# A change to a kernel

A Trainium2 kernel in Tile for eight cores. Each change is traced through the code before it is run; then its result is given, and at the end why.

## The inputs

From the reference program:

~~~python
D_MODEL = 1024
BATCH = 1
SEQ = 512
DEPTH = 2
N_MIXERS = 2
N_ATT_LAYERS = (DEPTH + 1) // 2
N_HGRN_LAYERS = DEPTH // 2
FOX_HEADS = 16
FOX_HEAD_DIM = D_MODEL // FOX_HEADS
FOX_Q_BLOCK = 128
HGRN_EXPAND = 128
HGRN_HEADS = D_MODEL // HGRN_EXPAND
HGRN_DK = HGRN_EXPAND
HGRN_DV = D_MODEL // HGRN_HEADS
HGRN_CHUNK = 64
FFN_DIM = 2816
CONV_WIDTH = 3
RMS_EPS = 1e-6
kernel_name = "fox_hgrn2_convffn_hybrid"
_first_inputs = setup_float32
_narrow_inputs = setup_float32
_drawn_inputs = setup_float32
def setup_float32(seed: int = 0) -> dict:
    key = jax.random.key(0)
    ks = jax.random.split(key, 16)
    D, F = D_MODEL, FFN_DIM
    nrm = lambda k, shape, s: jax.random.normal(k, shape, jnp.float32) * s
    return {
        "x": nrm(ks[0], (BATCH, SEQ, D), 1.0),
        "att_norm_g": 1.0 + nrm(ks[1], (N_ATT_LAYERS, D), 0.02),
        "att_w_in": nrm(ks[2], (N_ATT_LAYERS, D, 3 * D + FOX_HEADS), D ** -0.5),
        "att_b_f": 3.0 + nrm(ks[3], (N_ATT_LAYERS, FOX_HEADS), 0.5),
        "att_w_out": nrm(ks[4], (N_ATT_LAYERS, D, D), D ** -0.5),
        "hgrn_norm_g": 1.0 + nrm(ks[5], (N_HGRN_LAYERS, D), 0.02),
        "hgrn_w_in": nrm(ks[6], (N_HGRN_LAYERS, D, 4 * D), D ** -0.5),
        "hgrn_lb_logits": nrm(ks[7], (DEPTH, D), 0.1),
        "hgrn_onorm_g": 1.0 + nrm(ks[8], (N_HGRN_LAYERS, D), 0.02),
        "hgrn_w_out": nrm(ks[9], (N_HGRN_LAYERS, D, D), D ** -0.5),
        "ffn_norm_g": 1.0 + nrm(ks[10], (DEPTH, D), 0.02),
        "ffn_w_up": nrm(ks[11], (DEPTH, D, 2 * F), D ** -0.5),
        "ffn_conv_w": nrm(ks[12], (DEPTH, CONV_WIDTH, 2 * F), CONV_WIDTH ** -0.5),
        "ffn_conv_b": nrm(ks[13], (DEPTH, 2 * F), 0.02),
        "ffn_w_down": nrm(ks[14], (DEPTH, F, D), F ** -0.5),
        "final_norm_g": 1.0 + nrm(ks[15], (D,), 0.02),
    }
def setup_float32(seed=0):
    import zlib
    import numpy as np
    out = dict(_first_inputs(seed))
    spreads = {}
    factors = {}
    for name, (base, spread) in spreads.items():
        noise = np.random.default_rng([zlib.crc32(name.encode()), seed]).standard_normal(out[name].shape)
        drawn = base * np.exp(spread * noise) if base else spread * noise
        out[name] = __import__('jax').numpy.asarray(drawn.astype(out[name].dtype))
    for name, factor in factors.items():
        out[name] = (out[name] * factor).astype(out[name].dtype)
    return out
def setup_float32(seed=0):
    out = dict(_narrow_inputs(seed))
    wider = {'att_norm_g': 4.7,
     'hgrn_norm_g': 4.32,
     'hgrn_lb_logits': 9.69,
     'hgrn_onorm_g': 7.0,
     'ffn_norm_g': 3.04,
     'final_norm_g': 3.22}
    for name, times in wider.items():
        mean = out[name].mean()
        out[name] = (mean + times * (out[name] - mean)).astype(out[name].dtype)
    return out
def setup_float32(seed=0):
    import zlib
    import numpy as np
    out = dict(_drawn_inputs(seed))
    spreads = {}
    factors = {}
    for name, (base, spread) in spreads.items():
        noise = np.random.default_rng([zlib.crc32(name.encode()), seed]).standard_normal(out[name].shape)
        drawn = base * np.exp(spread * noise) if base else spread * noise
        out[name] = __import__('jax').numpy.asarray(drawn.astype(out[name].dtype))
    for name, factor in factors.items():
        out[name] = (out[name] * factor).astype(out[name].dtype)
    return out
def setup_inputs():
    return {k: jnp.asarray(v).astype(jnp.bfloat16) for k, v in setup_float32(0).items()}
~~~

## The kernel

This version passes the check below.

~~~python
import contextlib
import numpy as np
import ml_dtypes
import concourse.bass as bass
import concourse.tile as tile
from concourse import mybir
BF = mybir.dt.bfloat16
F32 = mybir.dt.float32
I32 = mybir.dt.int32
AF = mybir.ActivationFunctionType
OP = mybir.AluOpType
AX = mybir.AxisListType
C8 = ("core_a", "core_b", "hbm")
GROUPS = [list(range(8))]
S, D, KT = 512, 1024, 8
NB = 4
FF = 352
MW = (128, 128, 96)
EPS = 1e-6
def input_shard_spec():
    return {
        "att_w_out": (None, None, C8),
        "hgrn_w_out": (None, None, C8),
        "ffn_w_down": (None, None, C8),
        "hgrn_norm_g": (None, C8),
        "hgrn_onorm_g": (None, C8),
        "ffn_norm_g": (None, C8),
        "final_norm_g": (C8,),
        "hgrn_lb_logits": (None, C8),
        "att_b_f": (None, C8),
    }
def _consts():
    i = np.arange(128)
    tri = (i[:, None] <= i[None, :]).astype(np.float32)
    m2 = np.concatenate([tri, np.ones((128, 384), np.float32)], 1)
    neg = np.where(i[None, :] <= i[:, None], 0.0, -1e30).astype(np.float32)
    hm = np.zeros((128, 128), np.float32)
    sub = (i[:64, None] <= i[None, :64]).astype(np.float32)
    hm[0:64, 0:64] = sub
    hm[0:64, 64:128] = 1.0
    hm[64:128, 64:128] = sub
    ident = np.eye(128, dtype=np.float32)
    c = np.concatenate([ident, neg, hm, m2], 1)
    return c.astype(ml_dtypes.bfloat16)
def kernel(tc: tile.TileContext, ins: dict, outs: list) -> None:
    nc = tc.nc
    V, A, G, T = nc.vector, nc.scalar, nc.gpsimd, nc.tensor
    out = outs[0]
    cnp = _consts()
    cdram = nc.inline_tensor(cnp, name="constmat")
    pid = nc.sync.partition_id()
    with tc.sbuf_pool(name="w", bufs=1) as wp, tc.sbuf_pool(name="act", bufs=1) as ap_, \
            tc.sbuf_pool(name="tmp", bufs=3) as tp, tc.psum_pool(name="ps", bufs=8) as pp, \
            contextlib.ExitStack() as early_scope, contextlib.ExitStack() as late_scope:
        ep = early_scope.enter_context(tc.sbuf_pool(name="early", bufs=1))
        lp = None
        def ps(shape=(128, 512), dt=F32, name="ps"):
            return pp.tile(list(shape), dt, name=name, tag="ps")
        def wt(shape, dt=BF, name=None):
            return wp.tile(list(shape), dt, name=name)
        def at(shape, dt=BF, name=None):
            return ap_.tile(list(shape), dt, name=name)
        cst = wt([128, 896], name="cst")
        x = ins["x"]
        xt = [ep.tile([128, D], BF, name=f"xt{b}") for b in range(NB)]
        nc.sync.dma_start(out=xt[0][:], in_=x[0, 0:128, :])
        nc.sync.dma_start(out=cst[:], in_=cdram[:, :])
        ident, neg, hmask, m2 = cst[:, 0:128], cst[:, 128:256], cst[:, 256:384], cst[:, 384:896]
        wvf = wt([128, KT, 130], name="wvf")
        wqk = wt([128, KT, 256], name="wqk")
        aw = ins["att_w_in"][0, :, :].rearrange("(k p) c -> p k c", p=128)
        vr = wt([8, 128], name="vr")
        nc.sync.dma_start(out=vr[:], in_=ins["att_norm_g"][0, :].rearrange("(k p) -> k p", p=128))
        nc.sync.dma_start(out=wvf[:, :, 0:128], in_=aw[:, :, bass.ds(pid * 128 + 2048, 128)])
        with nc.allow_non_contiguous_dma(reason="two gate columns"):
            nc.sync.dma_start(out=wvf[:, :, 128:130], in_=aw[:, :, bass.ds(pid * 2 + 3072, 2)])
        for b in range(1, NB):
            nc.sync.dma_start(out=xt[b][:], in_=x[0, b * 128:(b + 1) * 128, :])
        nc.sync.dma_start(out=wqk[:, :, 0:128], in_=aw[:, :, bass.ds(pid * 128, 128)])
        nc.sync.dma_start(out=wqk[:, :, 128:256], in_=aw[:, :, bass.ds(pid * 128 + 1024, 128)])
        bfr = wt([1, 2], name="bfr")
        nc.sync.dma_start(out=bfr[:], in_=ins["att_b_f"][0:1, :])
        wo = wt([128, KT, 128], name="wo")
        nc.sync.dma_start(out=wo[:], in_=ins["att_w_out"][0, :, :].rearrange("(k p) c -> p k c", p=128))
        xs = at([128, NB, 128], name="xs")
        nc.sync.dma_start(out=xs[:], in_=x[0, :, :].rearrange("(b p) d -> p b d", p=128)[:, :, bass.ds(pid * 128, 128)])
        gr = wt([1, 640], name="gr")
        nc.sync.dma_start(out=gr[:, 0:256], in_=ins["ffn_norm_g"][:, :].flatten().rearrange("(o d) -> o d", o=1))
        nc.sync.dma_start(out=gr[:, 256:384], in_=ins["hgrn_norm_g"][0:1, :])
        nc.sync.dma_start(out=gr[:, 384:512], in_=ins["hgrn_onorm_g"][0:1, :])
        nc.sync.dma_start(out=gr[:, 512:640], in_=ins["final_norm_g"][:].rearrange("(o d) -> o d", o=1))
        lbr = wt([2, 128], name="lbr")
        nc.sync.dma_start(out=lbr[:], in_=ins["hgrn_lb_logits"][:, :])
        cvr = wt([8, 2, FF], name="cvr")
        nc.sync.dma_start(out=cvr[0:6, :, :], in_=ins["ffn_conv_w"][:, :, :].rearrange("l j (h f) -> (l j) h f", h=2)[:, :, bass.ds(pid * FF, FF)])
        nc.sync.dma_start(out=cvr[6:8, :, :], in_=ins["ffn_conv_b"][:, :].rearrange("l (h f) -> l h f", h=2)[:, :, bass.ds(pid * FF, FF)])
        wup, wdn = [], []
        def load_ffn(l):
            u = wt([128, KT, 2, FF], name=f"wup{l}")
            src = ins["ffn_w_up"][l, :, :].rearrange("(k p) (h f) -> p k h f", p=128, h=2)
            for h in range(2):
                nc.sync.dma_start(out=u[:, :, h, :], in_=src[:, :, h, bass.ds(pid * FF, FF)])
            d = wt([128, 3, KT, 128], name=f"wdn{l}")
            dsrc = ins["ffn_w_down"][l, :, :].rearrange("(r f) c -> f r c", f=FF)
            for m in range(3):
                nc.sync.dma_start(out=d[0:MW[m], m, :, :], in_=dsrc[m * 128:m * 128 + MW[m], :, :])
            wup.append(u)
            wdn.append(d)
        load_ffn(0)
        whg = wt([128, KT, 4, 128], name="whg")
        hsrc = ins["hgrn_w_in"][0, :, :].rearrange("(k p) (j c) -> p k j c", p=128, j=4)
        for j in range(4):
            nc.sync.dma_start(out=whg[:, :, j, :], in_=hsrc[:, :, j, bass.ds(pid * 128, 128)])
        who = wt([128, KT, 128], name="who")
        nc.sync.dma_start(out=who[:], in_=ins["hgrn_w_out"][0, :, :].rearrange("(k p) c -> p k c", p=128))
        load_ffn(1)
        oT = [at([128, KT, S], name=f"oT{i}") for i in range(2)]
        hF = [at([128, KT, S + 2], name=f"hF{i}") for i in range(2)]
        hH = at([128, KT, S], name="hH")
        hid = [at([128, 3, KT, S], name=f"hid{i}") for i in range(2)]
        stt = [at([128, NB, KT], F32, name=f"stt{i}") for i in range(5)]
        fin = at([128, NB, KT, 128], name="fin")
        hT = ep.tile([128, KT, S], BF, name="hT")
        xr = at([128, NB, 128], F32, name="xr")
        ones1 = wt([1, 128], name="ones1")
        V.memset(ones1[:], 1.0)
        for t in hF:
            V.memset(t[:, :, 0:2], 0.0)
        crow = ep.tile([128, S], BF, name="crow")
        sel = wt([128, 2, 128], name="sel")
        G.memset(sel[:], 0.0)
        nhl = ep.tile([128, 2, NB, 128], BF, name="nhl")
        G.memset(nhl[:], 0.0)
        for h in range(2):
            G.memset(sel[64 * h:64 * h + 64, h, :], 1.0)
        tiny = wt([128, 64], F32, name="tiny")
        G.memset(tiny[:], 1e-30)
        abd = [wt([128, 128], name=f"abd{i}") for i in range(2)]
        for t in abd:
            G.memset(t[:], 0.0)
        gA = wt([128, KT], name="gA")
        p = ps([128, KT], BF)
        T.transpose(p[:], vr[:], ident[0:8, 0:8])
        V.tensor_copy(gA[:], p[:])
        gB = wt([128, 640], name="gB")
        lbT = wt([128, 2], F32, name="lbT")
        ha, hb, hna = (wt([128, 1], F32, name=n) for n in ("ha", "hb", "hna"))
        cv = wt([128, 3, 2, 8], F32, name="cv")
        def prep():
            for i in range(2):
                p = ps([128, 320])
                T.matmul(p[:], ones1[:], gr[:, i * 320:(i + 1) * 320], start=True, stop=True)
                A.copy(gB[:, i * 320:(i + 1) * 320], p[:])
            p = ps([128, 2], BF)
            T.transpose(p[:], lbr[:], ident[0:2, 0:2])
            V.tensor_copy(lbT[:], p[:])
            V.tensor_tensor(lbT[:, 0:1], lbT[:, 1:2], lbT[:, 0:1], OP.subtract)
            A.activation(lbT[:, 1:2], lbT[:, 0:1], AF.Tanh, scale=0.5)
            V.tensor_scalar(ha[:], lbT[:, 1:2], -0.25, 0.25, OP.mult, OP.add)
            V.tensor_scalar(hna[:], lbT[:, 1:2], 0.25, -0.25, OP.mult, OP.add)
            V.tensor_scalar(hb[:], lbT[:, 1:2], 0.25, 0.75, OP.mult, OP.add)
            p = ps([128, 3, 2, 8], BF)
            for m in range(3):
                for h in range(2):
                    T.transpose(p[0:MW[m], m, h, :], cvr[:, h, m * 128:m * 128 + MW[m]], ident[0:8, 0:8])
            A.copy(cv[:, 0:2, :, :], p[:, 0:2, :, :])
            A.copy(cv[0:96, 2, :, :], p[0:96, 2, :, :])
        def rsqrt(ss, scale, n=1):
            xe = tp.tile([128, n], F32, name="rq_x")
            V.tensor_scalar(xe[:], ss, scale, EPS, OP.mult, OP.add)
            y = tp.tile([128, n], F32, name="rq_y")
            V.tensor_scalar(y[:].bitcast(I32), xe[:].bitcast(I32), -0.5, 1597463007.0, OP.mult, OP.add)
            t = tp.tile([128, n], F32, name="rq_t")
            for _ in range(3):
                V.scalar_tensor_tensor(t[:], y[:], y[:, 0:1], xe[:], OP.mult, OP.mult)
                V.tensor_scalar(t[:], t[:], -0.5, 1.5, OP.mult, OP.add)
                V.tensor_tensor(y[:], t[:], y[:], OP.mult)
            return y
        nsem = 64
        with tc.collective(replica_groups=GROUPS, sems=nsem,
                           shared_outs=[t[:] for t in (*oT, *hF, hH, *hid, *stt, fin)]) as cc:
            sems = list(cc.sems)
            def bcast(dst, src):
                s = sems.pop(0)
                inc = cc.remote_dma_broadcast_einops(dst, src, remote_sem=s, repeat="R p f -> S p R f")
                cc.wait_inc(s, inc, acquire=[dst])
            def s0(b):
                ss = tp.tile([128, 1], F32, name="ss0")
                xn = ep.tile([128, D], BF, name="xn", bufs=2)
                junk = xn
                if b % 2 == 0:
                    A.activation(junk[:], xt[b][:], AF.Square, accum_out=ss[:])
                else:
                    V.scalar_tensor_tensor(junk[:], xt[b][:], 1.0, xt[b][:], OP.mult, OP.mult, accum_out=ss[:])
                y = rsqrt(ss[:], 1.0 / D)
                V.tensor_scalar(xn[:], xt[b][:], y[:, 0:1], None, OP.mult)
                p = ps([128, KT, 128], BF)
                for k in range(KT):
                    T.transpose(p[:, k, :], xn[:, k * 128:(k + 1) * 128], ident)
                V.tensor_tensor(hT[:, :, b * 128:(b + 1) * 128], p[:], gA[:].unsqueeze(2).broadcast_to([128, KT, 128]), OP.mult)
            vtok = ep.tile([128, NB, 128], BF, name="vtok")
            nl = ep.tile([128, NB, 2], F32, name="nl")
            qT = ep.tile([128, S], BF, name="qT")
            kz = [ep.tile([128, S], BF, name=f"kz{h}") for h in range(2)]
            for h in range(2):
                G.memset(kz[h][64 - 64 * h:128 - 64 * h, :], 0.0)
            def vproj(b):
                p = ps([128, 130])
                for k in range(KT):
                    T.matmul(p[:], hT[:, k, b * 128:(b + 1) * 128], wvf[:, k, :], start=(k == 0), stop=False, skip_group_check=True)
                T.matmul(p[:, 128:130], ones1[:], bfr[:], start=False, stop=True, skip_group_check=True)
                V.tensor_copy(nl[:, b, :], p[:, 128:130])
                A.copy(vtok[:, b, :], p[:, 0:128])
            def qkproj(c):
                t0 = c * 256
                for j in range(2):
                    p = ps([128, 256])
                    for k in range(KT):
                        T.matmul(p[:], wqk[:, k, j * 128:(j + 1) * 128], hT[:, k, t0:t0 + 256], start=(k == 0), stop=(k == KT - 1))
                    if j == 0:
                        A.mul(qT[:, t0:t0 + 256], p[:], 0.125)
                    else:
                        A.copy(kz[0][0:64, t0:t0 + 256], p[0:64, :])
                        V.tensor_copy(kz[1][64:128, t0:t0 + 256], p[64:128, :])
            def gates():
                nls = ep.tile([128, NB * 2], F32, name="nls")
                A.activation(nls[:], nl[:].rearrange("p b h -> p (b h)"), AF.Softplus, scale=-1.0)
                n3 = nls[:].rearrange("p (b h) -> p b h", h=2)
                for h in range(2):
                    for o in (64 * h, 64 * h + 32):
                        V.tensor_copy(nhl[:, 0, :, o:o + 1], n3[:, :, h:h + 1])
                        V.tensor_tensor(nhl[:, 1, :, o:o + 1], n3[:, :, h:h + 1], nhl[:, 0, :, o:o + 1], OP.subtract)
                p = ps([128, S])
                for b in range(NB):
                    for i in range(2):
                        T.matmul(p[:, b * 128:S], nhl[:, i, b, :], m2[:, 0:S - b * 128], start=(b == 0 and i == 0), stop=(b == NB - 1 and i == 1), skip_group_check=True)
                V.tensor_copy(crow[:], p[:])
                for o in (32, 96):
                    V.tensor_tensor(crow[o:o + 1, :], p[o:o + 1, :], crow[o:o + 1, :], OP.subtract)
            def attn(b):
                n = (b + 1) * 128
                tb = slice(b * 128, (b + 1) * 128)
                po = ps([128, 128], name="po")
                for h in range(2):
                    hs = slice(64 * h, 64 * h + 64)
                    p = ps([128, n], name="psS")
                    T.matmul(p[:], qT[:, tb], kz[h][:, 0:n], start=True, stop=False, skip_group_check=True)
                    T.matmul(p[:], sel[:, h, :], crow[:, 0:n], start=False, stop=False, skip_group_check=True)
                    T.matmul(p[:, tb], ident, neg, start=False, stop=True, skip_group_check=True)
                    nm = tp.tile([128, 1], F32, name="nm")
                    V.tensor_reduce(nm[:], p[:], AX.X, OP.max, negate=True)
                    pe = ep.tile([128, S], BF, name="pexp", bufs=3)
                    sm = tp.tile([128, 1], F32, name="sm")
                    A.activation(pe[:, 0:n], p[:], AF.Exp, bias=nm[:], accum_out=sm[:])
                    rs = tp.tile([128, 1], F32, name="rs")
                    V.reciprocal(rs[:], sm[:])
                    dg = tp.tile([128, 128], BF, name="dg")
                    V.tensor_scalar(dg[:], ident, rs[:], None, OP.mult)
                    pt = ps([128, n], name="psT")
                    for j in range(b + 1):
                        T.matmul(pt[:, j * 128:(j + 1) * 128], pe[:, j * 128:(j + 1) * 128], dg[:], start=True, stop=True, skip_group_check=True)
                    pts = ep.tile([128, S], BF, name="pts", bufs=3)
                    (A.copy if h == 0 else V.tensor_copy)(pts[:, 0:n], pt[:])
                    for j in range(b + 1):
                        T.matmul(po[hs, :], vtok[:, j, hs], pts[:, j * 128:(j + 1) * 128], start=(j == 0), stop=(j == b))
                ob = tp.tile([128, 128], BF, name="ob")
                A.copy(ob[:], po[:])
                bcast(oT[0][:, :, tb], ob[:])
            def resid(b, si, p, xin):
                V.tensor_tensor(xr[:, b, :], p, xin, OP.add)
                st = tp.tile([128, 1], F32, name="st")
                junk = tp.tile([128, 128], BF, name="junk2")
                A.activation(junk[:], xr[:, b, :], AF.Square, accum_out=st[:])
                bcast(stt[si][:, b, :].unsqueeze(2), st[:])
            def norm(b, si, gi):
                ss = tp.tile([128, 1], F32, name="ssn")
                V.tensor_reduce(ss[:], stt[si][:, b, :], AX.X, OP.add)
                y = rsqrt(ss[:], 1.0 / D)
                h = tp.tile([128, 128], BF, name="hn")
                V.scalar_tensor_tensor(h[:], xr[:, b, :], y[:, 0:1], gB[:, gi * 128:(gi + 1) * 128], OP.mult, OP.mult)
                return h
            def norm_send(b, si, gi, dst, off):
                h = norm(b, si, gi)
                p = ps([128, 128], BF)
                T.transpose(p[:], h[:], ident)
                hs = tp.tile([128, 128], BF, name="hs")
                A.copy(hs[:], p[:])
                bcast(dst[:, :, off + b * 128:off + (b + 1) * 128], hs[:])
            def oproj(b, i, w, si):
                p = ps([128, 128])
                for r in range(KT):
                    T.matmul(p[:], oT[i][:, r, b * 128:(b + 1) * 128], w[:, r, :], start=(r == 0), stop=(r == KT - 1))
                resid(b, si, p[:], xs[:, b, :] if i == 0 else xr[:, b, :])
            def ffn_up(c, l):
                L = 256
                t0 = c * L
                for m in range(3):
                    mw = MW[m]
                    ys = []
                    for h in range(2):
                        p = ps([128, L + 2], name="psU")
                        for k in range(KT):
                            T.matmul(p[0:mw, :], wup[l][:, k, h, m * 128:m * 128 + mw], hF[l][:, k, t0:t0 + L + 2], start=(k == 0), stop=(k == KT - 1))
                        w = lambda j: cv[0:mw, m, h, l * 3 + j:l * 3 + j + 1]
                        y = lp.tile([128, L], F32, name=f"y{h}")
                        A.activation(y[0:mw, :], p[0:mw, 2:L + 2], AF.Identity, scale=w(2), bias=cv[0:mw, m, h, 6 + l:7 + l])
                        y1 = lp.tile([128, L], F32, name=f"yb{h}")
                        V.scalar_tensor_tensor(y1[0:mw, :], p[0:mw, 1:L + 1], w(1), y[0:mw, :], OP.mult, OP.add)
                        y2 = lp.tile([128, L], BF, name=f"yc{h}")
                        V.scalar_tensor_tensor(y2[0:mw, :], p[0:mw, 0:L], w(0), y1[0:mw, :], OP.mult, OP.add)
                        ys.append(y2)
                    sg = lp.tile([128, L], BF, name="sg")
                    A.activation(sg[0:mw, :], ys[0][0:mw, :], AF.Silu)
                    hd = lp.tile([128, L], BF, name="hd")
                    V.tensor_tensor(hd[0:mw, :], sg[0:mw, :], ys[1][0:mw, :], OP.mult)
                    bcast(hid[l][0:mw, m, :, t0:t0 + L], hd[0:mw, :])
            def ffn_down(b, l, si):
                p = ps([128, 128])
                n = 0
                for m in range(3):
                    mw = MW[m]
                    for r in range(KT):
                        T.matmul(p[:], hid[l][0:mw, m, r, b * 128:(b + 1) * 128], wdn[l][0:mw, m, r, :], start=(n == 0), stop=(n == 23))
                        n += 1
                resid(b, si, p[:], xr[:, b, :])
            def hg_tok(b):
                p = ps([128, 256])
                for k in range(KT):
                    T.matmul(p[:], hH[:, k, b * 128:(b + 1) * 128], whg[:, k, 2:4, :], start=(k == 0), stop=(k == KT - 1))
                A.copy(itok[:, b, :], p[:, 0:128])
                sg = lp.tile([128, 128], BF, name="sgh")
                A.activation(sg[:], p[:, 128:256], AF.Silu)
                G.tensor_tensor(sgt[:, b, :], sg[:], gB[:, 384:512], OP.mult)
            def hg_proj(c):
                L = 256
                t0 = c * L
                pq, pf = ps([128, L]), ps([128, L])
                for j, p in ((1, pf), (0, pq)):
                    for k in range(KT):
                        T.matmul(p[:], whg[:, k, j, :], hH[:, k, t0:t0 + L], start=(k == 0), stop=(k == KT - 1))
                th = lp.tile([128, L], F32, name="th")
                A.activation(th[:], pf[:], AF.Tanh, scale=0.5)
                sq = lp.tile([128, L], F32, name="sqh")
                A.activation(sq[:], pq[:], AF.Silu)
                f = lp.tile([128, L], F32, name="fh")
                V.tensor_scalar(f[:], th[:], ha[:], hb[:], OP.mult, OP.add)
                for s in range(4):
                    o = t0 + s * 64
                    V.tensor_tensor_scan(Pc[:, o:o + 64], f[:, s * 64:s * 64 + 64], tiny[:], 1.0, OP.mult, OP.max)
                kk = lp.tile([128, L], F32, name="kk")
                V.tensor_scalar(kk[:], th[:], hna[:], ha[:], OP.mult, OP.add)
                rp = lp.tile([128, L], F32, name="rp")
                V.reciprocal(rp[:], Pc[:, t0:t0 + L])
                V.tensor_tensor(ki[:, t0:t0 + L], kk[:], rp[:], OP.mult)
                V.tensor_tensor(qd[:, t0:t0 + L], sq[:], Pc[:, t0:t0 + L], OP.mult)
            def hg_core(b):
                o = b * 128
                P0, P1 = Pc[:, o + 63:o + 64], Pc[:, o + 127:o + 128]
                k0 = tp.tile([128, 64], BF, name="k0")
                V.tensor_scalar(k0[:], ki[:, o:o + 64], P0, None, OP.mult)
                p = ps([128, 128], name="psA")
                T.matmul(p[0:64, 0:64], ki[:, o:o + 64], qd[:, o:o + 64], start=True, stop=True, skip_group_check=True)
                T.matmul(p[0:64, 64:128], k0[:], qd[:, o + 64:o + 128], start=True, stop=True, skip_group_check=True)
                T.matmul(p[64:128, 64:128], ki[:, o + 64:o + 128], qd[:, o + 64:o + 128], start=True, stop=True, skip_group_check=True)
                ab = abd[b % 2]
                V.scalar_tensor_tensor(ab[0:64, :], p[0:64, :], 3e38, hmask[0:64, :], OP.min, OP.mult)
                V.scalar_tensor_tensor(ab[64:128, 64:128], p[64:128, 64:128], 3e38, hmask[64:128, 64:128], OP.min, OP.mult)
                po = ps([128, 128], name="po")
                T.matmul(po[:], ab[:], itok[:, b, :], start=True, stop=(b == 0))
                if b > 0:
                    q2 = tp.tile([128, 128], BF, name="q2")
                    V.tensor_copy(q2[:, 0:64], qd[:, o:o + 64])
                    V.tensor_scalar(q2[:, 64:128], qd[:, o + 64:o + 128], P0, None, OP.mult)
                    T.matmul(po[:], q2[:], S16[b - 1][:], start=False, stop=True)
                if b < NB - 1:
                    ks = tp.tile([128, 128], BF, name="ks")
                    V.tensor_scalar(ks[:, 0:64], k0[:], P1, None, OP.mult)
                    V.tensor_scalar(ks[:, 64:128], ki[:, o + 64:o + 128], P1, None, OP.mult)
                    pk = ps([128, 128], BF, name="pk")
                    T.transpose(pk[:], ks[:], ident)
                    kst = tp.tile([128, 128], BF, name="kst")
                    A.copy(kst[:], pk[:])
                    pu = ps([128, 128], name="pu")
                    T.matmul(pu[:], kst[:], itok[:, b, :], start=True, stop=True)
                    if b == 0:
                        V.tensor_copy(S32[0][:], pu[:])
                    else:
                        dc = tp.tile([128, 1], F32, name="dc")
                        V.tensor_tensor(dc[:], P0, P1, OP.mult)
                        V.scalar_tensor_tensor(S32[b][:], S32[b - 1][:], dc[:], pu[:], OP.mult, OP.add)
                    A.copy(S16[b][:], S32[b][:])
                so = tp.tile([128, 1], F32, name="so")
                junk = tp.tile([128, 128], BF, name="junk2")
                A.activation(junk[:], po[:], AF.Square, accum_out=so[:])
                y = rsqrt(so[:], 1.0 / 128)
                og = tp.tile([128, 128], BF, name="og")
                V.scalar_tensor_tensor(og[:], po[:], y[:, 0:1], sgt[:, b, :], OP.mult, OP.mult)
                pg = ps([128, 128], BF, name="pg")
                T.transpose(pg[:], og[:], ident)
                ob = tp.tile([128, 128], BF, name="ob")
                A.copy(ob[:], pg[:])
                bcast(oT[1][:, :, o:o + 128], ob[:])
            def finish(b):
                h = norm(b, 4 - 1, 4)
                bcast(fin[:, b, :, :], h[:])
                nc.sync.dma_start(out=out[0, b * 128:(b + 1) * 128, :], in_=fin[:, b, :, :].rearrange("p r d -> p (r d)"))
            def res_norm(stat, nrm):
                stat(0)
                for b in range(NB):
                    if b + 1 < NB:
                        stat(b + 1)
                    nrm(b)
            for b in range(NB):
                s0(b)
                vproj(b)
                if b % 2:
                    qkproj(b // 2)
            gates()
            prep()
            for b in range(NB):
                attn(b)
            res_norm(lambda b: oproj(b, 0, wo, 0), lambda b: norm_send(b, 0, 0, hF[0], 2))
            early_scope.close()
            lp = late_scope.enter_context(tc.sbuf_pool(name="late", bufs=2, reuse_waits="tile"))
            for c in range(2):
                ffn_up(c, 0)
            res_norm(lambda b: ffn_down(b, 0, 1), lambda b: norm_send(b, 1, 2, hH, 0))
            lt = lambda shape, dt, name: lp.tile(shape, dt, name=name, bufs=1)
            qd, ki = lt([128, S], BF, "qd"), lt([128, S], BF, "ki")
            Pc = lt([128, S], F32, "Pc")
            itok, sgt = lt([128, NB, 128], BF, "itok"), lt([128, NB, 128], BF, "sgt")
            S32 = [lt([128, 128], F32, f"S32_{i}") for i in range(NB)]
            S16 = [lt([128, 128], BF, f"S16_{i}") for i in range(NB)]
            for c in range(2):
                hg_proj(c)
                for b in (2 * c, 2 * c + 1):
                    hg_tok(b)
                for b in (2 * c, 2 * c + 1):
                    hg_core(b)
            res_norm(lambda b: oproj(b, 1, who, 2), lambda b: norm_send(b, 2, 1, hF[1], 2))
            for c in range(2):
                ffn_up(c, 1)
            res_norm(lambda b: ffn_down(b, 1, 3), finish)
~~~

## The check

Each version is built for the chip and then run in the instruction-level simulator with its race detector on. The run must end, and the outputs must be finite and agree with the reference within bounds. A version can fail by a data race, a semaphore race, a deadlock, NaN or inf, wrong values, a read of memory that it has not written, or a refusal by the build. The simulator fills memory that was never written with NaN and refuses most reads of bytes that still belong to an earlier tile. Tile gives a tile its slot at its first write; tiles of one tag take their slots in the order in which the code first writes them, while other ready work may be reordered; a deadlock over slots is found when the kernel is built.

## Change 1, to the kernel above

~~~diff
--- before.py
+++ after.py
@@ -1,6 +1,4 @@
 import contextlib
-import numpy as np
-import ml_dtypes
 import concourse.bass as bass
 import concourse.tile as tile
 from concourse import mybir
@@ -29,25 +27,10 @@
         "hgrn_lb_logits": (None, C8),
         "att_b_f": (None, C8),
     }
-def _consts():
-    i = np.arange(128)
-    tri = (i[:, None] <= i[None, :]).astype(np.float32)
-    m2 = np.concatenate([tri, np.ones((128, 384), np.float32)], 1)
-    neg = np.where(i[None, :] <= i[:, None], 0.0, -1e30).astype(np.float32)
-    hm = np.zeros((128, 128), np.float32)
-    sub = (i[:64, None] <= i[None, :64]).astype(np.float32)
-    hm[0:64, 0:64] = sub
-    hm[0:64, 64:128] = 1.0
-    hm[64:128, 64:128] = sub
-    ident = np.eye(128, dtype=np.float32)
-    c = np.concatenate([ident, neg, hm, m2], 1)
-    return c.astype(ml_dtypes.bfloat16)
 def kernel(tc: tile.TileContext, ins: dict, outs: list) -> None:
     nc = tc.nc
     V, A, G, T = nc.vector, nc.scalar, nc.gpsimd, nc.tensor
     out = outs[0]
-    cnp = _consts()
-    cdram = nc.inline_tensor(cnp, name="constmat")
     pid = nc.sync.partition_id()
     with tc.sbuf_pool(name="w", bufs=1) as wp, tc.sbuf_pool(name="act", bufs=1) as ap_, \
             tc.sbuf_pool(name="tmp", bufs=3) as tp, tc.psum_pool(name="ps", bufs=8) as pp, \
@@ -64,22 +47,22 @@
         x = ins["x"]
         xt = [ep.tile([128, D], BF, name=f"xt{b}") for b in range(NB)]
         nc.sync.dma_start(out=xt[0][:], in_=x[0, 0:128, :])
-        nc.sync.dma_start(out=cst[:], in_=cdram[:, :])
         ident, neg, hmask, m2 = cst[:, 0:128], cst[:, 128:256], cst[:, 256:384], cst[:, 384:896]
         wvf = wt([128, KT, 130], name="wvf")
         wqk = wt([128, KT, 256], name="wqk")
         aw = ins["att_w_in"][0, :, :].rearrange("(k p) c -> p k c", p=128)
         vr = wt([8, 128], name="vr")
+        nc.sync.dma_start(out=wvf[:, :, 0:128], in_=aw[:, :, bass.ds(pid * 128 + 2048, 128)])
         nc.sync.dma_start(out=vr[:], in_=ins["att_norm_g"][0, :].rearrange("(k p) -> k p", p=128))
-        nc.sync.dma_start(out=wvf[:, :, 0:128], in_=aw[:, :, bass.ds(pid * 128 + 2048, 128)])
+        nc.sync.dma_start(out=xt[1][:], in_=x[0, 128:256, :])
         with nc.allow_non_contiguous_dma(reason="two gate columns"):
             nc.sync.dma_start(out=wvf[:, :, 128:130], in_=aw[:, :, bass.ds(pid * 2 + 3072, 2)])
-        for b in range(1, NB):
+        bfr = wt([1, 2], name="bfr")
+        nc.sync.dma_start(out=bfr[:], in_=ins["att_b_f"][0:1, :])
+        for b in range(2, NB):
             nc.sync.dma_start(out=xt[b][:], in_=x[0, b * 128:(b + 1) * 128, :])
         nc.sync.dma_start(out=wqk[:, :, 0:128], in_=aw[:, :, bass.ds(pid * 128, 128)])
         nc.sync.dma_start(out=wqk[:, :, 128:256], in_=aw[:, :, bass.ds(pid * 128 + 1024, 128)])
-        bfr = wt([1, 2], name="bfr")
-        nc.sync.dma_start(out=bfr[:], in_=ins["att_b_f"][0:1, :])
         wo = wt([128, KT, 128], name="wo")
         nc.sync.dma_start(out=wo[:], in_=ins["att_w_out"][0, :, :].rearrange("(k p) c -> p k c", p=128))
         xs = at([128, NB, 128], name="xs")
@@ -94,45 +77,53 @@
         cvr = wt([8, 2, FF], name="cvr")
         nc.sync.dma_start(out=cvr[0:6, :, :], in_=ins["ffn_conv_w"][:, :, :].rearrange("l j (h f) -> (l j) h f", h=2)[:, :, bass.ds(pid * FF, FF)])
         nc.sync.dma_start(out=cvr[6:8, :, :], in_=ins["ffn_conv_b"][:, :].rearrange("l (h f) -> l h f", h=2)[:, :, bass.ds(pid * FF, FF)])
-        wup, wdn = [], []
-        def load_ffn(l):
-            u = wt([128, KT, 2, FF], name=f"wup{l}")
+        wup = [wt([128, KT, 2, FF], name=f"wup{l}") for l in range(2)]
+        wdn = [wt([128, 3, KT, 128], name=f"wdn{l}") for l in range(2)]
+        whg = wt([128, KT, 4, 128], name="whg")
+        who = wt([128, KT, 128], name="who")
+        def after(d, inst):
+            if inst is not None:
+                tc.add_manual_dep(d.ins, inst.ins.name, mybir.DependencyInfo(mybir.DependencyClass.Sync, mybir.DependencyReason.DATA), reason="load order")
+        def load_up(l, h, inst=None):
             src = ins["ffn_w_up"][l, :, :].rearrange("(k p) (h f) -> p k h f", p=128, h=2)
-            for h in range(2):
-                nc.sync.dma_start(out=u[:, :, h, :], in_=src[:, :, h, bass.ds(pid * FF, FF)])
-            d = wt([128, 3, KT, 128], name=f"wdn{l}")
+            after(nc.sync.dma_start(out=wup[l][:, :, h, :], in_=src[:, :, h, bass.ds(pid * FF, FF)]), inst)
+        def load_dn(l, m, inst=None):
             dsrc = ins["ffn_w_down"][l, :, :].rearrange("(r f) c -> f r c", f=FF)
-            for m in range(3):
-                nc.sync.dma_start(out=d[0:MW[m], m, :, :], in_=dsrc[m * 128:m * 128 + MW[m], :, :])
-            wup.append(u)
-            wdn.append(d)
-        load_ffn(0)
-        whg = wt([128, KT, 4, 128], name="whg")
-        hsrc = ins["hgrn_w_in"][0, :, :].rearrange("(k p) (j c) -> p k j c", p=128, j=4)
-        for j in range(4):
-            nc.sync.dma_start(out=whg[:, :, j, :], in_=hsrc[:, :, j, bass.ds(pid * 128, 128)])
-        who = wt([128, KT, 128], name="who")
-        nc.sync.dma_start(out=who[:], in_=ins["hgrn_w_out"][0, :, :].rearrange("(k p) c -> p k c", p=128))
-        load_ffn(1)
+            after(nc.sync.dma_start(out=wdn[l][0:MW[m], m, :, :], in_=dsrc[m * 128:m * 128 + MW[m], :, :]), inst)
+        def load_hg(j, inst=None):
+            hsrc = ins["hgrn_w_in"][0, :, :].rearrange("(k p) (j c) -> p k j c", p=128, j=4)
+            after(nc.sync.dma_start(out=whg[:, :, j, :], in_=hsrc[:, :, j, bass.ds(pid * 128, 128)]), inst)
+        def load_who(inst=None):
+            after(nc.sync.dma_start(out=who[:], in_=ins["hgrn_w_out"][0, :, :].rearrange("(k p) c -> p k c", p=128)), inst)
+        load_up(0, 0)
+        load_up(0, 1)
         oT = [at([128, KT, S], name=f"oT{i}") for i in range(2)]
         hF = [at([128, KT, S + 2], name=f"hF{i}") for i in range(2)]
         hH = at([128, KT, S], name="hH")
         hid = [at([128, 3, KT, S], name=f"hid{i}") for i in range(2)]
-        stt = [at([128, NB, KT], F32, name=f"stt{i}") for i in range(5)]
+        stt = [at([128, 2, KT + 1, 2], F32, name=f"stt{i}") for i in range(4)]
         fin = at([128, NB, KT, 128], name="fin")
         hT = ep.tile([128, KT, S], BF, name="hT")
         xr = at([128, NB, 128], F32, name="xr")
+        def tri(t, lo, hi, rows=slice(0, 128), n=128):
+            G.memset(t, lo)
+            G.affine_select(out=t, in_=t, compare_op=OP.is_ge, fill=hi, base=0, pattern=[[1, n]], channel_multiplier=-1)
+        G.memset(ident, 0.0)
+        G.affine_select(out=ident, in_=ident, compare_op=OP.not_equal, fill=1.0, base=0, pattern=[[-1, 128]], channel_multiplier=1)
+        tri(m2, 1.0, 0.0, n=512)
+        G.memset(neg, 0.0)
+        G.affine_select(out=neg, in_=neg, compare_op=OP.is_ge, fill=-1e30, base=0, pattern=[[-1, 128]], channel_multiplier=1)
+        tri(hmask, 1.0, 0.0)
+        mhalf = wt([128, 2], F32, name="mhalf")
+        G.memset(mhalf[:], -0.5)
+        for t in stt:
+            G.memset(t[:, :, KT, :], EPS)
         ones1 = wt([1, 128], name="ones1")
         V.memset(ones1[:], 1.0)
         for t in hF:
             V.memset(t[:, :, 0:2], 0.0)
-        crow = ep.tile([128, S], BF, name="crow")
-        sel = wt([128, 2, 128], name="sel")
-        G.memset(sel[:], 0.0)
         nhl = ep.tile([128, 2, NB, 128], BF, name="nhl")
         G.memset(nhl[:], 0.0)
-        for h in range(2):
-            G.memset(sel[64 * h:64 * h + 64, h, :], 1.0)
         tiny = wt([128, 64], F32, name="tiny")
         G.memset(tiny[:], 1e-30)
         abd = [wt([128, 128], name=f"abd{i}") for i in range(2)]
@@ -165,16 +156,9 @@
                     T.transpose(p[0:MW[m], m, h, :], cvr[:, h, m * 128:m * 128 + MW[m]], ident[0:8, 0:8])
             A.copy(cv[:, 0:2, :, :], p[:, 0:2, :, :])
             A.copy(cv[0:96, 2, :, :], p[0:96, 2, :, :])
-        def rsqrt(ss, scale, n=1):
-            xe = tp.tile([128, n], F32, name="rq_x")
-            V.tensor_scalar(xe[:], ss, scale, EPS, OP.mult, OP.add)
+        def rsqrt(ms, n=1):
             y = tp.tile([128, n], F32, name="rq_y")
-            V.tensor_scalar(y[:].bitcast(I32), xe[:].bitcast(I32), -0.5, 1597463007.0, OP.mult, OP.add)
-            t = tp.tile([128, n], F32, name="rq_t")
-            for _ in range(3):
-                V.scalar_tensor_tensor(t[:], y[:], y[:, 0:1], xe[:], OP.mult, OP.mult)
-                V.tensor_scalar(t[:], t[:], -0.5, 1.5, OP.mult, OP.add)
-                V.tensor_tensor(y[:], t[:], y[:], OP.mult)
+            G.tensor_tensor(y[:], ms, mhalf[:, 0:n], OP.pow)
             return y
         nsem = 64
         with tc.collective(replica_groups=GROUPS, sems=nsem,
@@ -188,11 +172,9 @@
                 ss = tp.tile([128, 1], F32, name="ss0")
                 xn = ep.tile([128, D], BF, name="xn", bufs=2)
                 junk = xn
-                if b % 2 == 0:
-                    A.activation(junk[:], xt[b][:], AF.Square, accum_out=ss[:])
-                else:
-                    V.scalar_tensor_tensor(junk[:], xt[b][:], 1.0, xt[b][:], OP.mult, OP.mult, accum_out=ss[:])
-                y = rsqrt(ss[:], 1.0 / D)
+                A.activation(junk[:], xt[b][:], AF.Square, scale=1.0 / 32, accum_out=ss[:])
+                V.tensor_scalar(ss[:], ss[:], EPS, None, OP.add)
+                y = rsqrt(ss[:])
                 V.tensor_scalar(xn[:], xt[b][:], y[:, 0:1], None, OP.mult)
                 p = ps([128, KT, 128], BF)
                 for k in range(KT):
@@ -200,10 +182,10 @@
                 V.tensor_tensor(hT[:, :, b * 128:(b + 1) * 128], p[:], gA[:].unsqueeze(2).broadcast_to([128, KT, 128]), OP.mult)
             vtok = ep.tile([128, NB, 128], BF, name="vtok")
             nl = ep.tile([128, NB, 2], F32, name="nl")
-            qT = ep.tile([128, S], BF, name="qT")
             kz = [ep.tile([128, S], BF, name=f"kz{h}") for h in range(2)]
+            qz = [ep.tile([128, S], BF, name=f"qz{h}") for h in range(2)]
             for h in range(2):
-                G.memset(kz[h][64 - 64 * h:128 - 64 * h, :], 0.0)
+                G.memset(qz[h][64 - 64 * h:128 - 64 * h, :], 1.0)
             def vproj(b):
                 p = ps([128, 130])
                 for k in range(KT):
@@ -218,7 +200,8 @@
                     for k in range(KT):
                         T.matmul(p[:], wqk[:, k, j * 128:(j + 1) * 128], hT[:, k, t0:t0 + 256], start=(k == 0), stop=(k == KT - 1))
                     if j == 0:
-                        A.mul(qT[:, t0:t0 + 256], p[:], 0.125)
+                        A.mul(qz[0][0:64, t0:t0 + 256], p[0:64, :], 0.125)
+                        V.tensor_scalar(qz[1][64:128, t0:t0 + 256], p[64:128, :], 0.125, None, OP.mult)
                     else:
                         A.copy(kz[0][0:64, t0:t0 + 256], p[0:64, :])
                         V.tensor_copy(kz[1][64:128, t0:t0 + 256], p[64:128, :])
@@ -227,16 +210,18 @@
                 A.activation(nls[:], nl[:].rearrange("p b h -> p (b h)"), AF.Softplus, scale=-1.0)
                 n3 = nls[:].rearrange("p (b h) -> p b h", h=2)
                 for h in range(2):
-                    for o in (64 * h, 64 * h + 32):
+                    for o in (64 - 64 * h, 96 - 64 * h):
                         V.tensor_copy(nhl[:, 0, :, o:o + 1], n3[:, :, h:h + 1])
                         V.tensor_tensor(nhl[:, 1, :, o:o + 1], n3[:, :, h:h + 1], nhl[:, 0, :, o:o + 1], OP.subtract)
                 p = ps([128, S])
                 for b in range(NB):
                     for i in range(2):
                         T.matmul(p[:, b * 128:S], nhl[:, i, b, :], m2[:, 0:S - b * 128], start=(b == 0 and i == 0), stop=(b == NB - 1 and i == 1), skip_group_check=True)
-                V.tensor_copy(crow[:], p[:])
-                for o in (32, 96):
-                    V.tensor_tensor(crow[o:o + 1, :], p[o:o + 1, :], crow[o:o + 1, :], OP.subtract)
+                for h in range(2):
+                    r = slice(64 - 64 * h, 128 - 64 * h)
+                    (V.tensor_copy if h else A.copy)(kz[h][r, :], p[r, :])
+                    o = 96 - 64 * h
+                    V.tensor_tensor(kz[h][o:o + 1, :], p[o:o + 1, :], kz[h][o:o + 1, :], OP.subtract)
             def attn(b):
                 n = (b + 1) * 128
                 tb = slice(b * 128, (b + 1) * 128)
@@ -244,8 +229,7 @@
                 for h in range(2):
                     hs = slice(64 * h, 64 * h + 64)
                     p = ps([128, n], name="psS")
-                    T.matmul(p[:], qT[:, tb], kz[h][:, 0:n], start=True, stop=False, skip_group_check=True)
-                    T.matmul(p[:], sel[:, h, :], crow[:, 0:n], start=False, stop=False, skip_group_check=True)
+                    T.matmul(p[:], qz[h][:, tb], kz[h][:, 0:n], start=True, stop=False, skip_group_check=True)
                     T.matmul(p[:, tb], ident, neg, start=False, stop=True, skip_group_check=True)
                     nm = tp.tile([128, 1], F32, name="nm")
                     V.tensor_reduce(nm[:], p[:], AX.X, OP.max, negate=True)
@@ -256,7 +240,7 @@
                     V.reciprocal(rs[:], sm[:])
                     dg = tp.tile([128, 128], BF, name="dg")
                     V.tensor_scalar(dg[:], ident, rs[:], None, OP.mult)
-                    pt = ps([128, n], name="psT")
+                    pt = ps([128, n], BF, name="psT")
                     for j in range(b + 1):
                         T.matmul(pt[:, j * 128:(j + 1) * 128], pe[:, j * 128:(j + 1) * 128], dg[:], start=True, stop=True, skip_group_check=True)
                     pts = ep.tile([128, S], BF, name="pts", bufs=3)
@@ -266,35 +250,40 @@
                 ob = tp.tile([128, 128], BF, name="ob")
                 A.copy(ob[:], po[:])
                 bcast(oT[0][:, :, tb], ob[:])
-            def resid(b, si, p, xin):
-                V.tensor_tensor(xr[:, b, :], p, xin, OP.add)
-                st = tp.tile([128, 1], F32, name="st")
-                junk = tp.tile([128, 128], BF, name="junk2")
-                A.activation(junk[:], xr[:, b, :], AF.Square, accum_out=st[:])
-                bcast(stt[si][:, b, :].unsqueeze(2), st[:])
-            def norm(b, si, gi):
-                ss = tp.tile([128, 1], F32, name="ssn")
-                V.tensor_reduce(ss[:], stt[si][:, b, :], AX.X, OP.add)
-                y = rsqrt(ss[:], 1.0 / D)
-                h = tp.tile([128, 128], BF, name="hn")
-                V.scalar_tensor_tensor(h[:], xr[:, b, :], y[:, 0:1], gB[:, gi * 128:(gi + 1) * 128], OP.mult, OP.mult)
+            def resid(c, si, p, xin):
+                V.tensor_tensor(xr[:, 2 * c:2 * c + 2, :], p, xin, OP.add)
+                st = tp.tile([128, 2], F32, name="st")
+                for i in range(2):
+                    junk = tp.tile([128, 128], BF, name="junk2")
+                    A.activation(junk[:], xr[:, 2 * c + i, :], AF.Square, scale=1.0 / 32, accum_out=st[:, i:i + 1])
+                bcast(stt[si][:, c, 0:KT, :], st[:])
+            def norm(c, si, gi):
+                ms = tp.tile([128, 2], F32, name="ssn")
+                V.tensor_reduce(ms[:], stt[si][:, c, :, :].rearrange("p r b -> p b r"), AX.X, OP.add)
+                y = rsqrt(ms[:], 2)
+                h = tp.tile([128, 2, 128], BF, name="hn")
+                for i in range(2):
+                    V.scalar_tensor_tensor(h[:, i, :], xr[:, 2 * c + i, :], y[:, i:i + 1], gB[:, gi * 128:(gi + 1) * 128], OP.mult, OP.mult)
                 return h
-            def norm_send(b, si, gi, dst, off):
-                h = norm(b, si, gi)
-                p = ps([128, 128], BF)
-                T.transpose(p[:], h[:], ident)
-                hs = tp.tile([128, 128], BF, name="hs")
+            def norm_send(c, si, gi, dst, off):
+                h = norm(c, si, gi)
+                p = ps([128, 256], BF)
+                for i in range(2):
+                    T.transpose(p[:, i * 128:(i + 1) * 128], h[:, i, :], ident)
+                hs = tp.tile([128, 256], BF, name="hs")
                 A.copy(hs[:], p[:])
-                bcast(dst[:, :, off + b * 128:off + (b + 1) * 128], hs[:])
-            def oproj(b, i, w, si):
-                p = ps([128, 128])
-                for r in range(KT):
-                    T.matmul(p[:], oT[i][:, r, b * 128:(b + 1) * 128], w[:, r, :], start=(r == 0), stop=(r == KT - 1))
-                resid(b, si, p[:], xs[:, b, :] if i == 0 else xr[:, b, :])
-            def ffn_up(c, l):
+                bcast(dst[:, :, off + c * 256:off + (c + 1) * 256], hs[:])
+            def oproj(c, i, w, si):
+                p = ps([128, 2, 128])
+                for bb in range(2):
+                    b = 2 * c + bb
+                    for r in range(KT):
+                        T.matmul(p[:, bb, :], oT[i][:, r, b * 128:(b + 1) * 128], w[:, r, :], start=(r == 0), stop=(r == KT - 1))
+                resid(c, si, p[:], xs[:, 2 * c:2 * c + 2, :] if i == 0 else xr[:, 2 * c:2 * c + 2, :])
+            def ffn_up(c, l, ms):
                 L = 256
                 t0 = c * L
-                for m in range(3):
+                for m in ms:
                     mw = MW[m]
                     ys = []
                     for h in range(2):
@@ -314,15 +303,17 @@
                     hd = lp.tile([128, L], BF, name="hd")
                     V.tensor_tensor(hd[0:mw, :], sg[0:mw, :], ys[1][0:mw, :], OP.mult)
                     bcast(hid[l][0:mw, m, :, t0:t0 + L], hd[0:mw, :])
-            def ffn_down(b, l, si):
-                p = ps([128, 128])
-                n = 0
-                for m in range(3):
-                    mw = MW[m]
-                    for r in range(KT):
-                        T.matmul(p[:], hid[l][0:mw, m, r, b * 128:(b + 1) * 128], wdn[l][0:mw, m, r, :], start=(n == 0), stop=(n == 23))
-                        n += 1
-                resid(b, si, p[:], xr[:, b, :])
+            def ffn_down(c, l, si):
+                p = ps([128, 2, 128])
+                for bb in range(2):
+                    b = 2 * c + bb
+                    n = 0
+                    for m in range(3):
+                        mw = MW[m]
+                        for r in range(KT):
+                            T.matmul(p[:, bb, :], hid[l][0:mw, m, r, b * 128:(b + 1) * 128], wdn[l][0:mw, m, r, :], start=(n == 0), stop=(n == 23))
+                            n += 1
+                resid(c, si, p[:], xr[:, 2 * c:2 * c + 2, :])
             def hg_tok(b):
                 p = ps([128, 256])
                 for k in range(KT):
@@ -391,8 +382,9 @@
                     A.copy(S16[b][:], S32[b][:])
                 so = tp.tile([128, 1], F32, name="so")
                 junk = tp.tile([128, 128], BF, name="junk2")
-                A.activation(junk[:], po[:], AF.Square, accum_out=so[:])
-                y = rsqrt(so[:], 1.0 / 128)
+                A.activation(junk[:], po[:], AF.Square, scale=128 ** -0.5, accum_out=so[:])
+                V.tensor_scalar(so[:], so[:], EPS, None, OP.add)
+                y = rsqrt(so[:])
                 og = tp.tile([128, 128], BF, name="og")
                 V.scalar_tensor_tensor(og[:], po[:], y[:, 0:1], sgt[:, b, :], OP.mult, OP.mult)
                 pg = ps([128, 128], BF, name="pg")
@@ -400,44 +392,67 @@
                 ob = tp.tile([128, 128], BF, name="ob")
                 A.copy(ob[:], pg[:])
                 bcast(oT[1][:, :, o:o + 128], ob[:])
-            def finish(b):
-                h = norm(b, 4 - 1, 4)
-                bcast(fin[:, b, :, :], h[:])
-                nc.sync.dma_start(out=out[0, b * 128:(b + 1) * 128, :], in_=fin[:, b, :, :].rearrange("p r d -> p (r d)"))
-            def res_norm(stat, nrm):
-                stat(0)
-                for b in range(NB):
-                    if b + 1 < NB:
-                        stat(b + 1)
-                    nrm(b)
+            def finish(c):
+                h = norm(c, 3, 4)
+                for i in range(2):
+                    b = 2 * c + i
+                    bcast(fin[:, b, :, :], h[:, i, :])
+                    nc.sync.dma_start(out=out[0, b * 128:(b + 1) * 128, :], in_=fin[:, b, :, :].rearrange("p r d -> p (r d)"))
             for b in range(NB):
                 s0(b)
                 vproj(b)
-                if b % 2:
-                    qkproj(b // 2)
             gates()
+            qkproj(0)
+            for m in range(3):
+                load_dn(0, m)
+            qkproj(1)
             prep()
-            for b in range(NB):
-                attn(b)
-            res_norm(lambda b: oproj(b, 0, wo, 0), lambda b: norm_send(b, 0, 0, hF[0], 2))
+            attn(0)
+            attn(1)
+            oproj(0, 0, wo, 0)
+            attn(2)
+            attn(3)
+            norm_send(0, 0, 0, hF[0], 2)
+            oproj(1, 0, wo, 0)
+            norm_send(1, 0, 0, hF[0], 2)
             early_scope.close()
             lp = late_scope.enter_context(tc.sbuf_pool(name="late", bufs=2, reuse_waits="tile"))
-            for c in range(2):
-                ffn_up(c, 0)
-            res_norm(lambda b: ffn_down(b, 0, 1), lambda b: norm_send(b, 1, 2, hH, 0))
+            ffn_up(0, 0, (0, 1, 2))
+            ffn_up(1, 0, (0, 1))
+            ffn_down(0, 0, 1)
+            ffn_up(1, 0, (2,))
+            norm_send(0, 1, 2, hH, 0)
+            ffn_down(1, 0, 1)
+            norm_send(1, 1, 2, hH, 0)
+            for j in (1, 0, 2, 3):
+                load_hg(j)
+            load_who()
             lt = lambda shape, dt, name: lp.tile(shape, dt, name=name, bufs=1)
             qd, ki = lt([128, S], BF, "qd"), lt([128, S], BF, "ki")
             Pc = lt([128, S], F32, "Pc")
             itok, sgt = lt([128, NB, 128], BF, "itok"), lt([128, NB, 128], BF, "sgt")
-            S32 = [lt([128, 128], F32, f"S32_{i}") for i in range(NB)]
-            S16 = [lt([128, 128], BF, f"S16_{i}") for i in range(NB)]
+            S32 = [lt([128, 128], F32, f"S32_{i}") for i in range(NB - 1)]
+            S16 = [lt([128, 128], BF, f"S16_{i}") for i in range(NB - 1)]
             for c in range(2):
                 hg_proj(c)
                 for b in (2 * c, 2 * c + 1):
                     hg_tok(b)
-                for b in (2 * c, 2 * c + 1):
-                    hg_core(b)
-            res_norm(lambda b: oproj(b, 1, who, 2), lambda b: norm_send(b, 2, 1, hF[1], 2))
-            for c in range(2):
-                ffn_up(c, 1)
-            res_norm(lambda b: ffn_down(b, 1, 3), finish)
+            hg_core(0)
+            hg_core(1)
+            load_up(1, 0)
+            load_up(1, 1)
+            for m in range(3):
+                load_dn(1, m)
+            oproj(0, 1, who, 2)
+            hg_core(2)
+            hg_core(3)
+            norm_send(0, 2, 1, hF[1], 2)
+            oproj(1, 1, who, 2)
+            norm_send(1, 2, 1, hF[1], 2)
+            ffn_up(0, 1, (0, 1, 2))
+            ffn_up(1, 1, (0, 1))
+            ffn_down(0, 1, 3)
+            ffn_up(1, 1, (2,))
+            finish(0)
+            ffn_down(1, 1, 3)
+            finish(1)
~~~

### Trace

1. The hunks in order.
- Imports, `_consts` and the `constmat` DMA go; `cst` is now filled by GpSimd.
- The loads of `vr`, `wvf`, `xt[1]` and `bfr` are reordered.
- `load_ffn` and the inline `whg` and `who` loads become `load_up`, `load_dn`, `load_hg` and `load_who`, all but `load_up(0, 0)` and `load_up(0, 1)` called later. `after` always gets `inst=None`.
- `stt` becomes four tiles [128,2,9,2]. `mhalf` is new; `sel` and `crow` go.
- `rsqrt` becomes one GpSimd `pow`. Norm scales move into `Square`.
- `qT` becomes `qz[0..1]`. The gate rows move into the spare half of `kz`.
- `psT` becomes BF.
- `resid`, `norm`, `norm_send`, `oproj`, `ffn_down` and `finish` work on pairs of blocks. `ffn_up` takes `ms`.
- `S32` and `S16` shrink to three tiles each, and the driver order changes.

2. Do the generated constants equal the old ones?
- `ident`: memset 0; p−j ≠ 0 keeps 0, and the diagonal gets 1.
- `m2`: memset 1, kept where j−p ≥ 0. Columns 128 to 511 always keep 1, as the old ones block did.
- `neg`: kept at 0 where p−j ≥ 0, else −1e30.
- `hmask`: the old blocks (triangle, ones, zeros, triangle) make up one 128-wide triangle, which is what `tri(hmask, 1.0, 0.0)` gives.
- Each in-place select reads only its own partitions, so no Q7 core needs another core's bytes. All four slices, 896 columns, are written before `T.transpose(p[:], vr[:], ident[0:8, 0:8])`. They match.

3. Is every weight loaded before its first read? `wdn[0]` loads before `qkproj(1)` and is read in `ffn_down(0, 0, 1)`. `whg` j=1,0,2,3 and `who` load before `hg_proj`. `wup[1]` and `wdn[1]` load before `ffn_up(0, 1, ...)`. `bfr` now loads before `vproj`. The tiles exist at the top and have one writer per region, so Tile orders the reads. No hole appears.

4. The norms. `Square` with scale 1/32 gives x²/1024.
- In `resid`, `st[:, i:i+1]` holds one core's share for one block, and the broadcast fills `stt[si][:, c, 0:KT, :]`, shape [128,8,2]. `G.memset(t[:, :, KT, :], EPS)` fills the ninth entry.
- The reduce over r adds 8 shares and EPS once, giving ms [128,2]. `pow` with −0.5 is the inverse root.
- Does the local memset race with remote writes? Entry 8 and entries 0 to 7 are disjoint bytes, and the reduce follows the wait with `acquire=[dst]`.
- `s0` and `hg_core` add EPS explicitly, and 128**−0.5 squared is 1/128. All operands of the GpSimd `pow` are in SBUF, never PSUM. Indices 0 to 3 fit four `stt` tiles.

5. The attention algebra. For h=0, `qz[0]` rows 0:64 hold q/8 and rows 64:128 hold 1.0. `kz[0]` rows 0:64 hold k and rows 64:128 hold the gate sums.
- `nhl` columns at h=0 are o=64 and 96; at h=1, o=0 and 32. `p` has the full sum in those rows and zero in the other rows of the half.
- Row 64 of `kz[0]` is the bf16 rounding, and row 96 becomes p minus its rounding, so a sum with ones restores the gate. This replaces `sel` and `crow`.
- Are all rows written? For h=0, rows 64:128 come from `gates` and rows 0:64 from `qkproj`; h=1 mirrors that. `qkproj(0)` and `qkproj(1)` cover 512 columns before `attn`. The subtraction has one PSUM input and one SBUF input, which VectorE allows.

6. Is `pt = ps([128, n], BF, name="psT")` a legal target for `T.matmul(pt[:, ...], pe, dg)`? The Trainium skill's PSUM page says TensorE writes fp32 on trn2 except transposes, which write the input dtype. This is an ordinary matmul by a scaled diagonal, so the page speaks against it.
- As arithmetic it is harmless: each call has `start=True, stop=True`, one nonzero product per output, no accumulation, and the result was already rounded to bf16 in `pts`.
- The largest tile is 512 × 2 = 1024 bytes, one bank. Whether the builder enforces the fp32 rule is not printed, so the suspicion stays open.

7. Two groups in one bank: `oproj` and `ffn_down` use p [128,2,128] F32, 1024 bytes. Group bb=0 ends with stop before bb=1 starts. By the Trainium skill's PSUM page, `first_mm` clears bits and leaves data. bb=0 accumulates no more, so its sum survives, and `resid` reads after both.

8. Do the semaphores suffice? `attn` 4, `resid` 2×4 = 8, `norm_send` 2×3 = 6, `ffn_up` 2×2×3 = 12, `hg_core` 4, `finish` 4: 38 in all, of 64. Each pops its own.

9. Driver order.
- `oproj(0)` needs `oT[0]` columns 0:256, sent by `attn(0)` and `attn(1)`.
- `ffn_up(0, 0, ...)` reads `hF` columns 0 to 257: two zeros and the 256 sent by `norm_send(0)`. c=1 reads 256 to 513.
- `ffn_down(0, 0, 1)` needs `hid` columns 0:256 for all three m; `ffn_up(0, 0, (0, 1, 2))` sent them. `ffn_down(1, 0, 1)` follows m=2 of c=1.
- `norm_send(0, 1, ...)` reads `xr` blocks 0 and 1 written by `ffn_down(0)`, while `ffn_down(1)` touches blocks 2 and 3.
- `hg_core(3)` reads `S16[2]` and writes none, so three tiles suffice.
- Each wait follows its send in the same order on every core, and no slot of `ps`, `tmp` or `late` is held for a later-coded writer. No cycle shows.

10. Space: `hn` and `hs` each grow 256 bytes × 3 slots. `constmat` never lay in SBUF, `sel` and `crow` go, and the late tiles shrink. Growth is under 2 KiB.

11. Weighing: the values, waits, slots and indices trace through. The riskiest spot is the BF `psT`. It would be met first, as a build refusal, if the fp32 rule is enforced for matmul; no printed line shows that check, and its values need no fp32. The riskiest new access otherwise is the `kz` gate half, closed by the row cover of step 5. A pass is the likelier forecast, with the refusal as the rival.

Verdict before the run: it passes the check (chance of passing: 60 in 100).

### Result

The version was refused by the build.

~~~text
AssertionError: matmul output must be fp32 out.dtype=bfloat16
~~~

## Why change 1 failed

Another version passed the same check. Against the failing version:

~~~diff
--- before.py
+++ after.py
@@ -240,7 +240,7 @@
                     V.reciprocal(rs[:], sm[:])
                     dg = tp.tile([128, 128], BF, name="dg")
                     V.tensor_scalar(dg[:], ident, rs[:], None, OP.mult)
-                    pt = ps([128, n], BF, name="psT")
+                    pt = ps([128, n], name="psT")
                     for j in range(b + 1):
                         T.matmul(pt[:, j * 128:(j + 1) * 128], pe[:, j * 128:(j + 1) * 128], dg[:], start=True, stop=True, skip_group_check=True)
                     pts = ep.tile([128, S], BF, name="pts", bufs=3)
~~~

The message `matmul output must be fp32 out.dtype=bfloat16` states the rule, and the Trainium skill's PSUM page says the same for trn2: TensorE writes fp32 to PSUM, except transposes, which write the input dtype.

Change 1 turned `pt = ps([128, n], name="psT")`, which took the helper's default `dt=F32`, into `pt = ps([128, n], BF, name="psT")`. The tile is filled by `T.matmul(pt[:, j * 128:(j + 1) * 128], pe[:, j * 128:(j + 1) * 128], dg[:], start=True, stop=True, skip_group_check=True)`. It turns the block over as a transpose would, and scales it by `dg`, but it is issued as a matmul, so the exception for transposes does not cover it. `skip_group_check=True` does not lift the dtype rule. The assertion is raised while the kernel is traced, likely at the first such call in `attn(0)`; the message names no line.

The other BF tiles from `ps` in the printed code, among them `pk`, `pg` and the one in `norm_send`, are written by `T.transpose` only, so `psT` is the single offender.

The repair drops `BF`, so the tile is F32 again. That cures the fault: the output has the required dtype, and rounding to bf16 happens in the copy into `pts`.

On a chip. The build refuses this version, so no program exists and nothing reaches a chip.

The trace in hindsight. Step 6 reached the exact line, stated the right rule and observed that the call is an ordinary matmul. It then left the matter open with "Whether the builder enforces the fp32 rule is not printed", and step 11, which named a refusal as the rival, still forecast a pass. The check printed above counts a refusal by the build as a failure, so the step should have closed as a refusal. The printed code also showed a pattern: every other BF tile from `ps` is the target of `T.transpose`, while matmul targets stay at the F32 default. The argument that the values do not need fp32 answers a question about accuracy, not about legality.

One smaller omission. Step 8's count of 38 is right. Step 10 says growth is 256 bytes × 3 slots for `hn` and `hs` each, which is right, but it omits that `rq_x` and `rq_t` go and that `qz` adds a second [128, S] tile in place of `qT`. These do not alter the outcome.

To carry over. When a change alters the dtype of a PSUM tile, look at the instruction that writes it: on trn2 a bf16 tile may be filled by `T.transpose` of bf16 data, but the target of an ordinary `T.matmul` (transpose mode off) must be fp32, even where the matmul only turns a block over.
